# A change to a kernel

A Trainium2 kernel in Tile. Each change is traced through the code before it is run; then its result is given, and at the end why.

## The inputs

From the reference program:

~~~python
D_MODEL = 1024
BATCH = 1
SEQ = 256
DEPTH = 2
MLA_HEADS = 8
QK_NOPE = 64
QK_ROPE = 32
V_HEAD = 64
Q_LORA = 256
KV_LORA = 256
ROPE_THETA = 10000.0
ATTN_BLOCK = 128
SC_GROUPS = 8
SC_WIDTH = 512
SC_K = 3
CF_GROUPS = 8
CF_WIDTH = 512
CF_K = 31
GM_GROUPS = 4
GM_WIDTH = 512
GM_CHUNK = 128
N_BRANCH = 4
FFN_HIDDEN = -(-8 * D_MODEL // (3 * 256)) * 256
N_IN = Q_LORA + KV_LORA + QK_ROPE + 3 * SC_WIDTH + 2 * CF_WIDTH + 2 * GM_WIDTH + N_BRANCH * D_MODEL
EPS = 1e-6
kernel_name = "hybrid_gated_parallel_encoder"
_drawn_inputs = setup_inputs
def setup_inputs(seed: int = 0) -> dict:
    key = jax.random.key(seed)
    ks = iter(jax.random.split(key, 40))
    def nrm(shape, scale):
        return jax.random.normal(next(ks), shape, jnp.float32) * scale
    def gain(shape):
        return 1.0 + nrm(shape, 0.05)
    L, D = DEPTH, D_MODEL
    x = jax.random.normal(next(ks), (BATCH, SEQ, D), jnp.float32)
    offs = jax.random.randint(next(ks), (BATCH, 1), 0, SEQ, dtype=jnp.int32)
    positions = jnp.arange(SEQ, dtype=jnp.int32)[None, :] + offs
    return {
        "x": x,
        "positions": positions,
        "norm_mix_pre": gain((L, D)),
        "w_in": nrm((L, D, N_IN), D ** -0.5),
        "mla_q_norm": gain((L, Q_LORA)),
        "w_uq": nrm((L, Q_LORA, MLA_HEADS * (QK_NOPE + QK_ROPE)), Q_LORA ** -0.5),
        "mla_kv_norm": gain((L, KV_LORA)),
        "w_ukv": nrm((L, KV_LORA, MLA_HEADS * (QK_NOPE + V_HEAD)), KV_LORA ** -0.5),
        "w_o_mla": nrm((L, MLA_HEADS * V_HEAD, D), (MLA_HEADS * V_HEAD) ** -0.5),
        "sc_conv_w": nrm((L, SC_K, SC_WIDTH), SC_K ** -0.5),
        "w_o_sc": nrm((L, SC_WIDTH, D), SC_WIDTH ** -0.5),
        "cf_conv_w": nrm((L, CF_K, CF_WIDTH), CF_K ** -0.5),
        "cf_conv_b": nrm((L, CF_WIDTH), 0.02),
        "cf_ln_g": gain((L, CF_WIDTH)),
        "cf_ln_b": nrm((L, CF_WIDTH), 0.02),
        "w_o_cf": nrm((L, CF_WIDTH, D), CF_WIDTH ** -0.5),
        "gm_ln_g": gain((L, GM_WIDTH)),
        "gm_ln_b": nrm((L, GM_WIDTH), 0.02),
        "gm_ws": nrm((L, GM_GROUPS, GM_CHUNK, GM_CHUNK), GM_CHUNK ** -0.5),
        "gm_bs": 1.0 + nrm((L, GM_GROUPS, GM_CHUNK), 0.02),
        "w_o_gm": nrm((L, GM_WIDTH, D), GM_WIDTH ** -0.5),
        "gate_b": nrm((L, N_BRANCH, D), 0.02),
        "w_out": nrm((L, D, D), D ** -0.5),
        "norm_mix_post": gain((L, D)),
        "norm_ffn_pre": gain((L, D)),
        "w_ffn_in": nrm((L, D, 2 * FFN_HIDDEN), D ** -0.5),
        "w_ffn_out": nrm((L, FFN_HIDDEN, D), FFN_HIDDEN ** -0.5),
        "norm_ffn_post": gain((L, D)),
    }
def setup_inputs(seed=0):
    import zlib
    import numpy as np
    out = dict(_drawn_inputs(seed))
    spreads = {}
    factors = {'mla_q_norm': 8.0,
     'mla_kv_norm': 7.617,
     'cf_conv_b': 3.09,
     'cf_ln_b': 5.963,
     'gm_ln_b': 5.527,
     'gm_bs': 5.712,
     'gate_b': 5.902,
     'cf_ln_g': 3.222,
     'gm_ln_g': 3.612}
    for name, (base, spread) in spreads.items():
        noise = np.random.default_rng([zlib.crc32(name.encode()), seed]).standard_normal(out[name].shape)
        drawn = base * np.exp(spread * noise) if base else spread * noise
        out[name] = __import__('jax').numpy.asarray(drawn.astype(out[name].dtype))
    for name, factor in factors.items():
        out[name] = (out[name] * factor).astype(out[name].dtype)
    return out
~~~

## The kernel

This version passes the check below.

~~~python
import math
from contextlib import ExitStack
import numpy as np
import concourse.bass as bass
import concourse.tile as tile
from concourse import mybir
from concourse.masks import make_identity
from concourse._compat import with_exitstack
F32 = mybir.dt.float32
F32R = mybir.dt.float32r
I32 = mybir.dt.int32
AF = mybir.ActivationFunctionType
ALU = mybir.AluOpType
AX = mybir.AxisListType
P = 128
L = 2
D = 1024
S = 256
T = S // P
KD = D // P
H = 8
DN = 64
DR = 32
DQ = DN + DR
CFK = 31
CPAD = CFK // 2
FH = 2816
EPS = 1e-6
NCOL = 148
KG = L * NCOL
UW = 2048
ROOM = 64
LEADS = (0, 6, 9, 12, 21)
FIRST = 544
O_CQ, O_CKV, O_KR = 0, 256, 512
O_SCB, O_SCC, O_SCX = 544, 1056, 1568
O_CFA, O_CFG, O_GMU, O_GMV, O_GATE = 2080, 2592, 3104, 3616, 4128
BRANCHES = (("sc", 1), ("gm", 3), ("mla", 0), ("cf", 2))
def unit_list():
    u = []
    def add(src, r0, r1, cols):
        u.append((src, r0, r1, cols))
    kr = (list(range(0, 256)) + list(range(512, 528)) + list(range(256, 512)) + list(range(528, 544)))
    for r0, r1 in ((0, 384), (384, 768), (768, 1024)):
        add("w_in", r0, r1, kr)
    for r0 in (0, 512):
        add("w_in", r0, r0 + 512, slice(O_GMV, O_GMV + 512))
    for j in range(2):
        for o in (O_CFG, O_CFA):
            add("w_in", 0, D, slice(o + 256 * j, o + 256 * (j + 1)))
    for j in range(2):
        add("w_in", 0, D, slice(O_GMU + 256 * j, O_GMU + 256 * (j + 1)))
    add("w_uq", 0, 256, slice(0, 768))
    add("w_ukv", 0, 256, slice(0, 1024))
    for j in range(2):
        for o in (O_SCC, O_SCX):
            add("w_in", 0, D, slice(o + 256 * j, o + 256 * (j + 1)))
    for j in range(2):
        add("w_in", 0, D, slice(O_SCB + 256 * j, O_SCB + 256 * (j + 1)))
    for b, gi in BRANCHES:
        for n in range(2):
            o = O_GATE + gi * D + 512 * n
            for r0 in (0, 512):
                add("w_in", r0, r0 + 512, slice(o, o + 512))
            add("w_o_" + b, 0, 512, slice(512 * n, 512 * (n + 1)))
    for n in range(2):
        for r0 in (0, 512):
            add("w_out", r0, r0 + 512, slice(512 * n, 512 * (n + 1)))
    for o in (0, FH):
        for r0 in (0, 512):
            add("w_ffn_in", r0, r0 + 512, slice(o, o + 512))
    for j in range(2, FH // 256):
        for o in (0, FH):
            add("w_ffn_in", 0, D, slice(o + 256 * j, o + 256 * (j + 1)))
    for j in range(FH // 256):
        add("w_ffn_out", 256 * j, 256 * (j + 1), slice(0, D))
    return u
def unit_width(u):
    _, r0, r1, cols = u
    n = len(cols) if isinstance(cols, list) else cols.stop - cols.start
    return (r1 - r0) // P * n
@with_exitstack
def hybrid_encoder(ctx: ExitStack, tc: tile.TileContext, wts, x_in, pos, invf, cols, rows, wst, out):
    nc = tc.nc
    clock = [0.7]
    at = {"ACT": 0.7, "DVE": 0.7, "POOL": 0.7, "SP": 0.7}
    dma = [1.5]
    done, last, touch = {}, {}, {}
    def mark(d, r, t):
        k = d.setdefault(r[0], {})
        k[r[1:]] = max(k.get(r[1:], 0.0), t)
    def when(d, r):
        return max([t for (lo, hi), t in d.get(r[0], {}).items() if lo < r[2] and r[1] < hi], default=0.0)
    pending = {e: [] for e in at}
    seq = [0]
    nested = [0]
    opened = {}
    def isap(v):
        return hasattr(v, "tensor") and hasattr(v, "shape")
    def width(a):
        n = 1
        for d in a.shape[1:]:
            n *= d
        return n
    def region(a):
        r = a.ap[1:]
        lo = a.offset
        return a.name, lo, lo + sum(abs(st) * (n - 1) for st, n in r) + 1
    def cost_act(op, outs, ins):
        return width(outs[0]) / 1200.0 + 0.195 + 0.05 * (len(ins) > 1) + 0.19 * (len(outs) > 1)
    def cost_dve(op, outs, ins):
        sb = all(a.space == bass.MemoryType.SB for a in ins)
        n = max(width(a) for a in (*outs, *ins[:1]))
        if op in ("tensor_copy", "tensor_scalar") and sb:
            n /= 2
        return n / 960.0 + 0.16 + 0.05 * (op == "scalar_tensor_tensor")
    def cost_pool(op, outs, ins):
        return 0.57 if op == "tensor_tensor" else 0.28
    class Op:
        def ready(self):
            return max([self.since] + [when(done, v) for v in self.ins] + [when(last, v) for v in self.outs])
        def order(self):
            return (self.rank() if callable(self.rank) else self.rank), self.n
    def clashes(outs, ins):
        found = []
        for regs, writes in ((outs, True), (ins, False)):
            for n, lo, hi in regs:
                for p in touch.get(n, ()):
                    if any(m == n and a < hi and lo < b for m, a, b in (p.outs + p.ins if writes else p.outs)):
                        found.append(p)
        return found
    class Engine:
        def __init__(self, eng, key, cost):
            self.eng, self.key, self.cost = eng, key, cost
        def __getattr__(self, op):
            f = getattr(self.eng, op)
            def run(*a, **k):
                rank, then, after = k.pop("rank", 1), k.pop("then", None), k.pop("after", [])
                aps = [v for v in (*a, *k.values()) if isap(v)]
                outs = [k.get("out", aps[0])] + [k[n] for n in ("accum_out",) if n in k]
                ins = [v for v in aps if not any(v is o for o in outs)]
                o = Op()
                seq[0] += 1
                o.n, o.key, o.rank, o.then, o.left, o.since = seq[0], self.key, rank, then, True, clock[0]
                o.cost = self.cost(op, outs, ins)
                o.emit = lambda: f(*a, **k)
                o.outs, o.ins = [region(v) for v in outs], [region(v) for v in ins]
                o.deps = clashes(o.outs, o.ins) + after
                for n in {r[0] for r in o.outs + o.ins}:
                    touch.setdefault(n, []).append(o)
                pending[self.key].append(o)
                return o
            return run
    def issue(o):
        e = o.key
        o.left = False
        pending[e].remove(o)
        for n in {r[0] for r in o.outs + o.ins}:
            touch[n].remove(o)
        at[e] = t = max(at[e], o.ready()) + o.cost
        for r in o.outs:
            mark(done, r, t + 0.08)
        for r in o.outs + o.ins:
            mark(last, r, t)
        o.emit()
        if o.then:
            o.then(t)
    def event(until):
        best = None
        for e, ops in pending.items():
            if not ops or at[e] > until:
                continue
            free = [(max(o.ready(), at[e]), o) for o in ops if not any(d.left for d in o.deps)]
            if not free:
                continue
            t = min(f[0] for f in free)
            if t <= until and (best is None or t < best[0]):
                best = t, min((o for f, o in free if f <= t + 0.01), key=Op.order)
        if best is None:
            return False
        issue(best[1])
        return True
    def pump(until):
        while event(until):
            pass
    def urge(ops):
        for o in ops:
            if o.left and o.rank != -1:
                o.rank = -1
                urge(o.deps)
    def flush(ops):
        if any(o.left for o in ops):
            urge(ops)
            t = clock[0]
            while any(o.left for o in ops):
                t += 0.1
                pump(t)
    class Tensor:
        def step(self, out, ins, us):
            regs, to = [region(v) for v in ins], region(out)
            flush(clashes([to], regs))
            if not nested[0]:
                t = max(when(done, r) for r in regs)
                while clock[0] + 0.15 < t:
                    clock[0] += 0.1
                    pump(clock[0])
                    poll()
            t = max([clock[0], opened.get(out.name, 0.0)] + [when(done, r) for r in regs])
            clock[0] = t + us
            mark(done, to, t + us + 0.18)
            mark(last, to, t + us + 0.18)
            for r in regs:
                mark(last, r, t + us)
            pump(clock[0])
        def matmul(self, out, lhsT, rhs, **k):
            n = width(out)
            self.step(out, (lhsT, rhs), n / 2400.0 + 0.0133 if rhs.dtype == F32R else n / 600.0 + 0.006 if n > 64 else 0.14)
            nc.tensor.matmul(out, lhsT, rhs, **k)
        def transpose(self, out, in_, identity):
            self.step(out, (in_,), 0.109 if clock[0] > 9.0 else 0.171)
            nc.tensor.transpose(out=out, in_=in_, identity=identity)
    act, dve, pool, sp, pe = Engine(nc.scalar, "ACT", cost_act), Engine(nc.vector, "DVE", cost_dve), Engine(nc.gpsimd, "POOL", cost_pool), Engine(nc.sync, "SP", lambda *a: 0.1), Tensor()
    cp = ctx.enter_context(tc.tile_pool(name="cp", bufs=1))
    wp = ctx.enter_context(tc.tile_pool(name="wp", bufs=1))
    sb = ctx.enter_context(tc.tile_pool(name="sb", bufs=1))
    ps = ctx.enter_context(tc.tile_pool(name="ps", bufs=1, space=bass.MemoryType.PSUM))
    B_RAW, B_HI, B_SLOT, B_BIG, B_GAIN = 4, 5, 25, 2, 2
    WARM = 16
    STEP = 7.0
    NEAR = 0
    FAST = -0.5
    cnt = [0]
    def nm(s):
        cnt[0] += 1
        return f"{s}_{cnt[0]}"
    def slot(dt=F32, s="s"):
        return sb.tile([P, 512], dt, tag="s", name=nm(s), bufs=B_SLOT)
    def big(s="h"):
        return sb.tile([P, D], F32, tag="big", name=nm(s), bufs=B_BIG)
    def small(n, s="c"):
        return sb.tile([P, n], F32, tag=f"c{n}", name=nm(s), bufs=6 if n < 8 else 4)
    rings = {"pb": [], "psd": []}
    held = set()
    def oldest(tag):
        return next(b for b in rings[tag] if b not in held)
    def psum(tag, s, hold):
        b = ps.tile([P, 512], F32, tag=tag, name=nm(s), bufs=4)
        n = b[:, 0:1].name
        if len(rings[tag]) == 4:
            old = oldest(tag)
            rings[tag].remove(old)
            flush(list(touch.get(old, ())))
            opened[n] = max(last.get(old, {}).values(), default=0.0) + 0.05
        rings[tag].append(n)
        if hold:
            held.add(n)
        return b
    def bank(s="pb", hold=False):
        return psum("pb", s, hold)
    def sbank(s="psd", hold=False):
        return psum("psd", s, hold)
    def load(dst, src, after=0.0):
        nc.sync.dma_start(dst, src)
        n = 4.0 * width(dst) * dst.shape[0]
        dma[0] = max(dma[0], clock[0] + 1.0, after + 1.0) + n / 400e3 + 0.15
        mark(done, region(dst), dma[0] + 1.8)
    units = unit_list()
    widths = [unit_width(u) for u in units]
    offs = [0]
    for w in widths:
        offs.append(offs[-1] + w)
    NU = len(units)
    stands = [u for u in range(NU) if units[u][2] - units[u][1] == D]
    leads = {stands[k] for k in LEADS}
    def phase(i):
        u = i % NU
        return (2 if u in leads else 1 if u in stands else 0) * ROOM // 4
    class Weights:
        def __init__(self):
            self.nd = self.ns = self.n = self.nf = 0
            self.raw, self.parts = {}, {}
        def load(self, i, t=0.0):
            l, u = divmod(i, NU)
            w, after = widths[u], t
            t = wp.tile([P, UW], F32, tag="raw", name=nm("raw"), bufs=B_RAW)
            o = (l * offs[-1] + offs[u]) * P
            src = wts[o : o + w * P].rearrange("(p w) -> p w", w=w)
            step = FIRST if i == 0 else w
            for c in range(0, w, step):
                load(t[:, c : c + step], src[:, c : c + step], after)
            self.raw[i] = t
        def split(self, i):
            w = widths[i % NU]
            both = wp.tile([P, 2 * UW + ROOM], F32R, tag="hl", name=nm("hl"), bufs=B_HI)
            at0 = phase(i)
            h, lo = both[:, at0 : at0 + UW], both[:, UW + at0 : 2 * UW + at0]
            raw = self.raw.pop(i)
            step = FIRST if i == 0 else 1024
            self.parts[i] = (h, lo)
            spans = [(c, min(w, c + step)) for c in range(0, w, step)]
            def rank():
                return 0 if i <= self.n + NEAR else 3
            for c, e in spans:
                act.copy(h[:, c:e], raw[:, c:e], rank=rank)
                dve.tensor_tensor(lo[:, c:e], raw[:, c:e], h[:, c:e], op=ALU.subtract, rank=rank, then=self.more if e == w else None)
        def more(self, t=0.0):
            if self.nd < L * NU:
                self.load(self.nd, t)
                self.nd += 1
                self.fill()
        def fill(self):
            while self.ns < min(self.nf + B_HI, self.nd):
                self.ns += 1
                self.split(self.ns - 1)
        def use(self, n):
            i = self.n
            self.n += 1
            while i not in self.parts:
                flush(list(pending["DVE"][:1]))
            w = widths[i % NU]
            return tuple(a[:, :w].rearrange("p (k n) -> p k n", n=n) for a in self.parts.pop(i))
        def free(self, n=1):
            self.nf += n
            self.fill()
    W = Weights()
    def split(hi, lo, src, rank=1):
        act.copy(hi, src, rank=rank)
        dve.tensor_tensor(lo, src, hi, op=ALU.subtract, rank=rank)
    def group(o, terms, first=True, last=True):
        n = len(terms)
        for i, (lh, ll, rh, rl) in enumerate(terms):
            pe.matmul(o, lh, rh, start=(first and i == 0), stop=False)
            pe.matmul(o, lh, rl, start=False, stop=False)
            pe.matmul(o, ll, rh, start=False, stop=(last and i == n - 1))
            poll()
    def transposes(o, ins, rows_out=P):
        for j, a in enumerate(ins):
            pe.transpose(out=o[:rows_out, j * P : (j + 1) * P], in_=a, identity=ident)
    mhalf = cp.tile([P, 2], F32, name="mhalf")
    pool.memset(mhalf, -0.5)
    warm = cp.tile([P, 2], F32, name="warm")
    act.activation(warm, mhalf, AF.Gelu_apprx_tanh)
    def rstd_of(r, ms, eps=EPS, rank=1):
        pool.tensor_scalar(r, ms, eps, None, op0=ALU.add, rank=rank)
        pool.tensor_tensor(r, r, mhalf[:, : ms.shape[-1]], op=ALU.pow, rank=rank)
    x = cp.tile([P, T, D], F32, name="x")
    def gain(l, i):
        g = sb.tile([P, D], F32, tag="gain", name=nm("gain"), bufs=B_GAIN)
        load(g, rows[l : l + 1, i * D : (i + 1) * D].partition_broadcast(P))
        return g
    def brow(l, i):
        g = slot(s="brow")
        o = 4 * D + 512 * i
        load(g, rows[l : l + 1, o : o + 512].partition_broadcast(P))
        return g
    def gate_row(l, gi, n):
        g = slot(s="brow")
        o = 4 * D + 4 * 512 + D * gi + 512 * n
        load(g, rows[l : l + 1, o : o + 512].partition_broadcast(P))
        return g
    for c in (slice(0, 512), slice(512, D)):
        load(x[:, 0, c], x_in[0:P, c])
    cos = cp.tile([P, T, 16], F32, name="cos")
    sin = cp.tile([P, T, 16], F32, name="sin")
    g_col = cos[:, 0, :KD]
    nc.scalar.dma_start(g_col, cols[:, KG : KG + KD])
    mark(done, region(g_col), 3.4)
    g_wide = sb.tile([P, D], F32, tag="gain", name="g_wide", bufs=B_GAIN).rearrange("p (k n) -> p k n", n=P)
    for j in range(2):
        k = slice(4 * j, 4 * j + 4)
        dve.tensor_copy(g_wide[:, k, :], g_col[:, k].rearrange("p (k o) -> p k o", o=1).broadcast_to([P, 4, P]))
    for _ in range(2):
        W.load(W.nd)
        W.nd += 1
    load(x[:, 1, :], x_in[P : 2 * P, :])
    for _ in range(2):
        W.load(W.nd)
        W.nd += 1
    qk0 = brow(0, 0)
    ident = cp.tile([P, P], F32, name="ident")
    make_identity(nc, ident)
    colt = cp.tile([P, L, NCOL], F32, name="colt")
    hcol = cp.tile([P, L, 124], F32, name="hcol")
    pii = sb.tile([P, T], I32, tag="pii", name="pii")
    fr = small(16, "fr")
    def tables():
        load(colt, cols[:, :KG].rearrange("p (l n) -> p l n", n=NCOL))
        for t in range(T):
            load(pii[:, t : t + 1], pos[0, t * P : (t + 1) * P].rearrange("(p o) -> p o", o=1))
        load(fr, invf)
    def rope_tables():
        pi = small(T, "pi")
        dve.tensor_copy(pi, pii)
        ang = small(T * 16, "ang")
        n = small(T * 16, "n")
        for t in range(T):
            dve.tensor_scalar(ang[:, t * 16 : (t + 1) * 16], fr, pi[:, t : t + 1], None, op0=ALU.mult)
        magic = 12582912.0
        dve.tensor_scalar(n, ang, float(np.float32(1.0 / (2 * math.pi))), None, op0=ALU.mult)
        dve.tensor_scalar(n, n, magic, None, op0=ALU.add)
        dve.tensor_scalar(n, n, magic, None, op0=ALU.subtract)
        c1 = 6.28125
        c2 = math.floor((2 * math.pi - c1) * 2**20) / 2**20
        c3 = 2 * math.pi - c1 - c2
        for c in (c1, c2, c3):
            dve.scalar_tensor_tensor(ang, n, -c, ang, op0=ALU.mult, op1=ALU.add)
        lim = 3.1415925
        dve.tensor_scalar(ang, ang, lim, -lim, op0=ALU.min, op1=ALU.max)
        act.activation(sin.rearrange("p t f -> p (t f)"), ang, AF.Sin)
        dve.scalar_tensor_tensor(n, ang, -1.0, ang, op0=ALU.mult, op1=ALU.max)
        dve.tensor_scalar(n, n, -1.0, math.pi / 2, op0=ALU.mult, op1=ALU.add)
        act.activation(cos.rearrange("p t f -> p (t f)"), n, AF.Sin)
    hth = cp.tile([P, T, KD, P], F32R, name="hth")
    htl = cp.tile([P, T, KD, P], F32R, name="htl")
    def pre_norm(t, g):
        h = big()
        ss = small(2)
        s1 = small(1)
        r = small(1)
        for j in range(2):
            c = slice(512 * j, 512 * (j + 1))
            act.activation(h[:, c], x[:, t, c], AF.Square, scale=D ** -0.5, accum_out=ss[:, j : j + 1], rank=FAST)
            if j == 0:
                pool.tensor_scalar(s1, ss[:, 0:1], EPS, None, op0=ALU.add, rank=FAST)
        rstd_of(r, ss[:, 1:2], s1, rank=FAST)
        if callable(g):
            g = g()
        for j in range(2):
            c = slice(512 * j, 512 * (j + 1))
            dve.scalar_tensor_tensor(h[:, c], x[:, t, c], r, g[j] if isinstance(g, list) else g[:, c], op0=ALU.mult, op1=ALU.mult, rank=FAST)
        def turn():
            for j in range(2):
                yield need(h)
                b = sbank()
                transposes(b, [h[:, 512 * j + P * k : 512 * j + P * (k + 1)] for k in range(4)])
                bv = b.rearrange("p (k n) -> p k n", n=P)
                split(hth[:, t, 4 * j : 4 * j + 4, :], htl[:, t, 4 * j : 4 * j + 4, :], bv, FAST)
        return turn()
    def post_norm(t, banks, g, store=False):
        y = big()
        ss = small(2)
        s1 = small(1)
        r = small(1)
        for j in range(2):
            c = slice(512 * j, 512 * (j + 1))
            sq = slot(s="sq")
            q = act.activation(sq, banks[j], AF.Square, scale=D ** -0.5, accum_out=ss[:, j : j + 1], rank=FAST)
            if j == 0:
                pool.tensor_scalar(s1, ss[:, 0:1], EPS, None, op0=ALU.add, rank=FAST)
            dve.tensor_tensor(y[:, c], banks[j], g[:, c], op=ALU.mult, rank=FAST, after=[q])
        rstd_of(r, ss[:, 1:2], s1, rank=FAST)
        for j in range(2):
            c = slice(512 * j, 512 * (j + 1))
            dve.scalar_tensor_tensor(x[:, t, c], y[:, c], r, x[:, t, c], op0=ALU.mult, op1=ALU.add, rank=FAST)
            if store:
                sp.dma_start(out[t * P : (t + 1) * P, c], x[:, t, c])
    pre = {}
    def ht(t, k):
        return hth[:, t, k, :], htl[:, t, k, :]
    def b_unit():
        wh, wl = W.use(256)
        b = bank()
        for f in range(2):
            c = slice(f * P, (f + 1) * P)
            o = b[:, f * S : (f + 1) * S].rearrange("p (t n) -> p t n", n=P)
            group(o, [(wh[:, k, c], wl[:, k, c], hth[:, :, k, :], htl[:, :, k, :]) for k in range(KD)])
        W.free()
        return b
    waiting = []
    order = [0]
    def need(*aps, after=0.0):
        return clock[0] + after, aps
    def start(g):
        order[0] += 1
        waiting.append([order[0], g, (0.0, ())])
        return g
    def ready(w):
        due, aps = w[2]
        if due > clock[0]:
            return False
        for a in aps:
            if when(done, region(a)) > clock[0] or clashes((), [region(a)]):
                return False
        if len(rings["psd"]) < 4:
            return True
        b = oldest("psd")
        return not touch.get(b) and max(last.get(b, {}).values(), default=0.0) <= clock[0]
    def poll():
        nested[0] += 1
        moved = True
        while moved:
            moved = False
            for w in list(waiting):
                if ready(w):
                    w[2] = next(w[1], None)
                    if w[2] is None:
                        waiting.remove(w)
                    moved = True
                    break
        nested[0] -= 1
    def drain(g):
        nested[0] += 1
        for w in waiting:
            if w[1] is g:
                waiting.remove(w)
                for _ in g:
                    pass
                break
        nested[0] -= 1
    rope_done = []
    def ft2(t):
        return t.rearrange("p (f n) -> p f n", f=2)
    def layer(l):
        cw = hcol[:, l, 0:124].rearrange("p (f k) -> p f k", k=CFK)
        cfb = colt[:, l, 124:128]
        cfg_, cfbb = colt[:, l, 128:132], colt[:, l, 132:136]
        scw = colt[:, l, 136:148].rearrange("p (f k) -> p f k", k=3)
        ops = {}
        qc = [slot(F32R, "cth") for _ in range(2)]
        ql = [slot(F32R, "ctl") for _ in range(2)]
        vn = []
        krs = []
        def mla_pre(t, b0, b1):
            ss = small(2)
            r = small(2)
            cn = slot(s="cn")
            kr = small(DR, "kr")
            for j, b in enumerate((b0, b1)):
                act.activation(cn[:, 256 * j : 256 * (j + 1)], b[:, :256], AF.Square, scale=1.0 / 16, accum_out=ss[:, j : j + 1])
                act.copy(kr[:, 16 * j : 16 * (j + 1)], b[:, 256:272])
            rstd_of(r, ss)
            for j, b in enumerate((b0, b1)):
                c = slice(256 * j, 256 * (j + 1))
                dve.scalar_tensor_tensor(cn[:, c], b[:, :256], r[:, j : j + 1], norm_qk[:, c], op0=ALU.mult, op1=ALU.mult)
            krs.append(kr)
            return cn
        def mla_tr(t, cn):
            yield need(cn)
            b = sbank()
            transposes(b, [cn[:, P * k : P * (k + 1)] for k in range(4)])
            for j in range(2):
                o = slice(t * P, (t + 1) * P)
                split(ft2(qc[j])[:, :, o], ft2(ql[j])[:, :, o], b[:, 256 * j : 256 * (j + 1)].rearrange("p (f n) -> p f n", f=2))
        def layer_stats(src):
            st = small(6, "st")
            mv = small(2, "mv")
            r = small(1)
            dve.bn_stats(st, src)
            dve.bn_aggr(mv, st)
            rstd_of(r, mv[:, 1:2])
            return mv, r
        def gm_pre(t, b):
            gv = slot(s="gv")
            act.activation(gv, b, AF.Gelu_apprx_tanh)
            mv, r = layer_stats(gv)
            dve.scalar_tensor_tensor(gv, gv, mv[:, 0:1], gm[0], op0=ALU.subtract, op1=ALU.mult)
            dve.scalar_tensor_tensor(gv, gv, r, gm[1], op0=ALU.mult, op1=ALU.add)
            vn.append(gv)
        ua, uv = [], []
        norm_qk = brow(l, 0) if l else qk0
        gm = []
        def gm_rows():
            gm.extend(brow(l, i) for i in (1, 2, 3))
            gm.append(slot(s="wst"))
            load(gm[3], wst[l])
        trs = []
        def compressed(t):
            drain(pre[t])
            bs = [bank(), bank()]
            for u in range(3):
                if t == 0:
                    ua.append(W.use(544))
                wh, wl = ua[u]
                ks = range(3 * u, min(KD, 3 * u + 3))
                for p in range(3):
                    for k in ks:
                        a, w = (ht(t, k)[p == 1], (wh, wl)[p == 2])
                        for n in range(2):
                            c = slice(272 * n, 272 * (n + 1))
                            pe.matmul(bs[n][:, :272], a, w[:, k % 3, c], start=(k == 0 and p == 0), stop=(k == KD - 1 and p == 2))
                        poll()
                if t == T - 1:
                    W.free()
            trs.append(start(mla_tr(t, mla_pre(t, *bs))))
        def gated(t):
            b = bank()
            for u in range(2):
                if t == 0:
                    uv.append(W.use(512))
                group(b, [ht(t, 4 * u + k) + (uv[u][0][:, k, :], uv[u][1][:, k, :]) for k in range(4)], u == 0, u == 1)
                if t == T - 1:
                    W.free()
            gm_pre(t, b)
        steps = [(compressed, t) for t in range(T)] + [(gated, t) for t in range(T)]
        if l == 0:
            first()
            for f, t in steps:
                if f is gated and t == 0:
                    gm_rows()
                    tables()
                f(t)
        else:
            gm_rows()
            for f, t in steps[::2] + steps[1::2]:
                f(t)
        if not rope_done:
            dve.tensor_scalar(hcol, colt[:, :, 0:124], 0.5, None, op0=ALU.mult)
            rope_done.append(True)
            rope_tables()
        zc = [slot(s="zc") for _ in range(2)]
        yc = [slot(s="yc") for _ in range(2)]
        for j in range(2):
            b = b_unit()
            th = slot(s="th")
            act.activation(th, b, AF.Tanh, scale=0.5)
            b = b_unit()
            dve.scalar_tensor_tensor(zc[j], th, 1.0, b, op0=ALU.add, op1=ALU.mult)
        def split_op(name, j, src):
            hi, lo = slot(F32R, name + "h"), slot(F32R, name + "l")
            split(hi, lo, src)
            ops[name][j] = (ft2(hi), ft2(lo))
        def cf_gen():
            ops["cf"] = [None, None]
            for j in range(2):
                y = ft2(yc[j])
                for f in range(2):
                    ff = 2 * j + f
                    act.activation(y[:, f, :], ft2(zc[j])[:, f, :], AF.Identity, bias=cfb[:, ff : ff + 1], scale=cw[:, ff, CPAD : CPAD + 1])
            for k in range(CFK):
                if k == CPAD:
                    continue
                a, e = max(0, CPAD - k), min(S, S + CPAD - k)
                for j in range(2):
                    y = ft2(yc[j])
                    for f in range(2):
                        ff = 2 * j + f
                        dve.scalar_tensor_tensor(y[:, f, a:e], ft2(zc[j])[:, f, a + k - CPAD : e + k - CPAD], cw[:, ff, k : k + 1], y[:, f, a:e], op0=ALU.mult, op1=ALU.add, rank=2)
            so = [slot(s="cfo") for _ in range(2)]
            xns = []
            for t in range(T):
                yield need(*yc)
                tt = slice(t * P, (t + 1) * P)
                b = sbank()
                transposes(b, [ft2(yc[f // 2])[:, f % 2, tt] for f in range(4)])
                mv, r = layer_stats(b)
                xn = slot(s="xn")
                dve.tensor_scalar(xn, b, mv[:, 0:1], r, op0=ALU.subtract, op1=ALU.mult)
                xns.append(xn)
            for t in range(T):
                yield need(xns[t])
                tt = slice(t * P, (t + 1) * P)
                b = sbank()
                transposes(b, [xns[t][:, P * f : P * (f + 1)] for f in range(4)])
                for f in range(4):
                    act.activation(ft2(so[f // 2])[:, f % 2, tt], b[:, P * f : P * (f + 1)], AF.Silu, bias=cfbb[:, f : f + 1], scale=cfg_[:, f : f + 1])
            for j in range(2):
                split_op("cf", j, so[j])
        g_cf = start(cf_gen())
        ug = []
        for j in range(2):
            b = b_unit()
            u = slot(s="gu")
            act.activation(u, b, AF.Gelu_apprx_tanh)
            ug.append(u)
        def gm_gen():
            ops["gm"] = [None, None]
            for j in range(2):
                yield need(*vn, gm[3])
                b = sbank()
                for gi in range(2):
                    g = 2 * j + gi
                    for t in range(T):
                        o = gi * S + t * P
                        pe.matmul(b[:, o : o + P], vn[t][:, g * P : (g + 1) * P], gm[3][:, g * P : (g + 1) * P], start=True, stop=True)
                y = slot(s="gy")
                bsb = gm[2][:, 256 * j : 256 * (j + 1)].rearrange("p (g n) -> p g n", g=2)
                for t in range(T):
                    tt = slice(t * P, (t + 1) * P)
                    dve.tensor_tensor(ft2(y)[:, :, tt], ft2(b)[:, :, tt], bsb, op=ALU.add)
                dve.tensor_tensor(y, y, ug[j], op=ALU.mult)
                split_op("gm", j, y)
        g_gm = start(gm_gen())
        for g in trs:
            drain(g)
        uqh, uql = W.use(768)
        qs, kss, vs = [], [], []
        def q3(a):
            return a[:, :384].rearrange("p (h d) -> p h d", d=DQ)
        def rope(dst1, dst2, r1, r2, c, s):
            n = 1
            for d in r1.shape[1:]:
                n *= d
            tmp = slot(s="rt")
            tv = [tmp[:, n * i : n * (i + 1)] for i in range(4)]
            if len(r1.shape) == 3:
                tv = [a.rearrange("p (h d) -> p h d", d=16) for a in tv]
            dve.tensor_tensor(tv[0], r1, c, op=ALU.mult)
            dve.tensor_tensor(tv[1], r2, s, op=ALU.mult)
            dve.tensor_tensor(tv[2], r2, c, op=ALU.mult)
            dve.tensor_tensor(tv[3], r1, s, op=ALU.mult)
            dve.tensor_tensor(dst1, tv[0], tv[1], op=ALU.subtract)
            dve.tensor_tensor(dst2, tv[2], tv[3], op=ALU.add)
        def ct(j, t, k):
            c = slice(t * P, (t + 1) * P)
            return ft2(qc[j])[:, k, c], ft2(ql[j])[:, k, c]
        for t in range(T):
            q = []
            for n in range(2):
                b = bank()
                c = slice(384 * n, 384 * (n + 1))
                group(b[:, :384], [ct(0, t, k) + (uqh[:, k, c], uql[:, k, c]) for k in range(2)])
                qq = slot(s="q")
                act.copy(qq[:, :384], b[:, :384])
                q.append(qq)
            qs.append(q)
        W.free()
        ukh, ukl = W.use(1024)
        for t in range(T):
            ks = [slot(s="k") for _ in range(2)]
            v = slot(s="v")
            for n in range(2):
                b = bank()
                c = slice(512 * n, 512 * (n + 1))
                group(b, [ct(1, t, k) + (ukh[:, k, c], ukl[:, k, c]) for k in range(2)])
                bv = b.rearrange("p (h d) -> p h d", d=2 * DN)
                act.copy(q3(ks[n])[:, :, 0:DN], bv[:, :, 0:DN])
                act.copy(v[:, 256 * n : 256 * (n + 1)].rearrange("p (h d) -> p h d", d=DN), bv[:, :, DN:])
            kss.append(ks)
            vs.append(v)
        W.free()
        def mla_gen():
            ops["mla"] = [None, None]
            scale = DQ ** -0.5
            for t in range(T):
                kr = krs[t]
                cb = cos[:, t : t + 1, :].broadcast_to([P, 4, 16])
                sb_ = sin[:, t : t + 1, :].broadcast_to([P, 4, 16])
                for n in range(2):
                    q = q3(qs[t][n])
                    rope(q[:, :, 64:80], q[:, :, 80:96], q[:, :, 64:80], q[:, :, 80:96], cb, sb_)
                kk = small(DR, "kk")
                rope(kk[:, 0:16], kk[:, 16:32], kr[:, 0:16], kr[:, 16:32], cos[:, t, :], sin[:, t, :])
                for n in range(2):
                    dve.tensor_copy(q3(kss[t][n])[:, :, 64:96], kk.rearrange("p (o d) -> p o d", o=1).broadcast_to([P, 4, DR]))
            kT = []
            for hp in range(4):
                yield need(kss[0][hp // 2], kss[1][hp // 2])
                b = sbank()
                transposes(b, [q3(kss[t][hp // 2])[:, 2 * (hp % 2) + j, :] for j in range(2) for t in range(T)], DQ)
                s = slot(s="kT")
                act.copy(s[:DQ, :], b[:DQ, :])
                kT.append(s[:DQ, :].rearrange("p (h n) -> p h n", h=2))
            qT = {}
            for t in range(T):
                for hh in range(2):
                    yield need(qs[t][hh])
                    b = sbank()
                    transposes(b, [q3(qs[t][hh])[:, j, :] for j in range(4)], DQ)
                    s = slot(s="qT")
                    act.copy(s[:DQ, :], b[:DQ, :])
                    for j in range(4):
                        qT[t, 4 * hh + j] = s[:DQ, P * j : P * (j + 1)]
            oT = [[slot(F32R, "oth") for _ in range(2)], [slot(F32R, "otl") for _ in range(2)]]
            sums, avs, pts, outs = {}, {}, {}, {}
            def scores(t, hp):
                if hp == 0:
                    sums[t] = small(H, "sums")
                yield need(qT[t, 2 * hp], kT[hp])
                b = sbank()
                for j in range(2):
                    pe.matmul(b[:, S * j : S * (j + 1)], qT[t, 2 * hp + j], kT[hp][:, j, :], start=True, stop=True)
                mx = small(2, "mx")
                dve.reduce_max(mx, ft2(b), axis=AX.X, negate=True)
                pool.tensor_scalar(mx, mx, scale, None, op0=ALU.mult)
                p = slot(s="p")
                for j in range(2):
                    act.activation(p[:, S * j : S * (j + 1)], b[:, S * j : S * (j + 1)], AF.Exp, bias=mx[:, j : j + 1], scale=scale, accum_out=sums[t][:, 2 * hp + j : 2 * hp + j + 1])
                pts[t, hp] = p
            def turn(t, hp):
                p = pts[t, hp]
                yield need(p)
                b = sbank()
                transposes(b, [p[:, P * i : P * (i + 1)] for i in range(4)])
                pt = slot(s="pt")
                act.copy(pt, b)
                pts[t, hp] = pt
            def values(t, hp):
                if hp == 0:
                    avs[t] = sbank("av", True)
                av, pt = avs[t], pts[t, hp]
                yield need(pt)
                for j in range(2):
                    h = 2 * hp + j
                    for kc in range(T):
                        i = 2 * j + kc
                        pe.matmul(av[:, DN * h : DN * (h + 1)], pt[:, P * i : P * (i + 1)], vs[kc][:, DN * h : DN * (h + 1)], start=(kc == 0), stop=(kc == T - 1))
                    yield need()
                if hp == 3:
                    rs = small(H, "rs")
                    dve.reciprocal(rs, sums[t])
                    o = slot(s="o")
                    dve.tensor_tensor(o.rearrange("p (h d) -> p h d", d=DN), av.rearrange("p (h d) -> p h d", d=DN), rs.rearrange("p (h o) -> p h o", o=1).broadcast_to([P, H, DN]), op=ALU.mult)
                    outs[t] = o
                    held.discard(av.name)
            def finish(t, hp):
                if hp == 3:
                    yield need(outs[t])
                    b = sbank()
                    transposes(b, [outs[t][:, P * i : P * (i + 1)] for i in range(4)])
                    for j in range(2):
                        c = slice(t * P, (t + 1) * P)
                        split(ft2(oT[0][j])[:, :, c], ft2(oT[1][j])[:, :, c], b[:, 256 * j : 256 * (j + 1)].rearrange("p (f n) -> p f n", f=2))
            steps = [(t, hp) for t in range(T) for hp in range(4)]
            for i in range(len(steps) + 3):
                begun = clock[0]
                for d, f in ((3, finish), (2, values), (1, turn), (0, scores)):
                    if 0 <= i - d < len(steps):
                        yield from f(*steps[i - d])
                yield need(after=max(0.0, begun + STEP - clock[0]))
            for j in range(2):
                ops["mla"][j] = (ft2(oT[0][j]), ft2(oT[1][j]))
        g_mla = start(mla_gen())
        ops["sc"] = [None, None]
        ysc = []
        for j in range(2):
            b = b_unit()
            c = slot(s="scc")
            act.copy(c, b)
            b = b_unit()
            z = slot(s="zs")
            dve.tensor_tensor(z, c, b, op=ALU.mult)
            y = slot(s="scy")
            for f in range(2):
                ff = 2 * j + f
                yf = ft2(y)[:, f, :]
                zf = ft2(z)[:, f, :]
                act.activation(yf, zf, AF.Copy, scale=scw[:, ff, 1:2])
                for k, a, e in ((0, 1, S), (2, 0, S - 1)):
                    dve.scalar_tensor_tensor(yf[:, a:e], zf[:, a + k - 1 : e + k - 1], scw[:, ff, k : k + 1], yf[:, a:e], op0=ALU.mult, op1=ALU.add)
            ysc.append(y)
        for j in range(2):
            b = b_unit()
            o = slot(s="sco")
            dve.tensor_tensor(o, b, ysc[j], op=ALU.mult)
            split_op("sc", j, o)
        g_post = gain(l, 1)
        ms = {(t, n): slot(s="m") for n in range(2) for t in range(T)}
        mh = [slot(F32R, "mh") for _ in range(4)]
        ml = [slot(F32R, "ml") for _ in range(4)]
        def m_turn(t, n):
            yield need(ms[t, n])
            tt = slice(t * P, (t + 1) * P)
            b = sbank()
            transposes(b, [ms[t, n][:, P * i : P * (i + 1)] for i in range(4)])
            for j in range(2):
                hi, lo = ft2(mh[2 * n + j])[:, :, tt], ft2(ml[2 * n + j])[:, :, tt]
                src = b[:, 256 * j : 256 * (j + 1)].rearrange("p (f n) -> p f n", f=2)
                act.mul(hi, src, 0.5)
                dve.scalar_tensor_tensor(lo, src, 0.5, hi, op0=ALU.mult, op1=ALU.subtract)
        side = {"gm": g_gm, "mla": g_mla, "cf": g_cf}
        turns = {}
        for bi, (name, gi) in enumerate(BRANCHES):
            for n in range(2):
                gb = gate_row(l, gi, n)
                bs = [bank() for _ in range(T)]
                for u in range(2):
                    wh, wl = W.use(512)
                    for t in range(T):
                        group(bs[t], [ht(t, 4 * u + k) + (wh[:, k, :], wl[:, k, :]) for k in range(4)], u == 0, u == 1)
                    W.free()
                gts = []
                for t in range(T):
                    gt = slot(s="gt")
                    dve.tensor_tensor(gt, bs[t], gb, op=ALU.add)
                    act.activation(gt, gt, AF.Tanh, scale=0.5)
                    gts.append(gt)
                if n == 0 and name in side:
                    drain(side[name])
                wh, wl = W.use(512)
                op = ops[name]
                for t in range(T):
                    tt = slice(t * P, (t + 1) * P)
                    b = bank()
                    group(b, [(op[k // 2][0][:, k % 2, tt], op[k // 2][1][:, k % 2, tt], wh[:, k, :], wl[:, k, :]) for k in range(4)])
                    m = ms[t, n]
                    if bi == 0:
                        dve.scalar_tensor_tensor(m, gts[t], 1.0, b, op0=ALU.add, op1=ALU.mult)
                    else:
                        dve.scalar_tensor_tensor(gts[t], gts[t], 1.0, b, op0=ALU.add, op1=ALU.mult)
                        dve.tensor_tensor(m, m, gts[t], op=ALU.add)
                    if bi == 3:
                        turns[t, n] = start(m_turn(t, n))
                W.free()
        g_ffn = gain(l, 2)
        wo = [W.use(512) for _ in range(4)]
        for t in range(T):
            tt = slice(t * P, (t + 1) * P)
            bs = [bank() for _ in range(2)]
            for u in range(2):
                drain(turns[t, u])
                for n in range(2):
                    wh, wl = wo[2 * n + u]
                    group(bs[n], [(ft2(mh[2 * u + k // 2])[:, k % 2, tt], ft2(ml[2 * u + k // 2])[:, k % 2, tt], wh[:, k, :], wl[:, k, :]) for k in range(4)], u == 0, u == 1)
                    if t == T - 1:
                        W.free()
            post_norm(t, bs, g_post)
            pre[t] = start(pre_norm(t, g_ffn))
        fh, fl, fts = [], [], []
        def f_turn(t, f, hs, ls):
            tt = slice(t * P, (t + 1) * P)
            n = 2 * len(hs)
            yield need(f)
            b = sbank()
            transposes(b, [f[:, P * i : P * (i + 1)] for i in range(n)])
            for j in range(len(hs)):
                split(ft2(hs[j])[:, :, tt], ft2(ls[j])[:, :, tt], b[:, 256 * j : 256 * (j + 1)].rearrange("p (f n) -> p f n", f=2))
        def hidden(n):
            hs, ls = [slot(F32R, "fh") for _ in range(n)], [slot(F32R, "fl") for _ in range(n)]
            fh.extend(hs)
            fl.extend(ls)
            return hs, ls
        hs, ls = hidden(2)
        wf = [W.use(512) for _ in range(4)]
        for t in range(T):
            drain(pre[t])
            bs = []
            for n in range(2):
                b = bank()
                for u in range(2):
                    wh, wl = wf[2 * n + u]
                    group(b, [ht(t, 4 * u + k) + (wh[:, k, :], wl[:, k, :]) for k in range(4)], u == 0, u == 1)
                    if t == T - 1:
                        W.free()
                bs.append(b)
            f = slot(s="f")
            act.activation(f, bs[0], AF.Silu)
            dve.tensor_tensor(f, f, bs[1], op=ALU.mult)
            fts.append(start(f_turn(t, f, hs, ls)))
        for j in range(2, FH // 256):
            b = b_unit()
            f = slot(s="f")
            act.activation(f, b, AF.Silu)
            b = b_unit()
            dve.tensor_tensor(f, f, b, op=ALU.mult)
            hs, ls = hidden(1)
            split(hs[0], ls[0], f)
        g_post = gain(l, 3)
        g_next = gain(l + 1, 0) if l + 1 < L else None
        NF = FH // 256
        TAIL = 4
        acc = [[(bank if t == 0 else sbank)("acc", True) for _ in range(2)] for t in range(T)]
        def ffn_out(t, j, w, ns=(0, 1)):
            tt = slice(t * P, (t + 1) * P)
            for k in range(2):
                lh, ll = ft2(fh[j])[:, k, tt], ft2(fl[j])[:, k, tt]
                st, sp = (j == 0 and k == 0), (j == NF - 1 and k == 1)
                for n in ns:
                    c = slice(512 * n, 512 * (n + 1))
                    o = acc[t][n]
                    pe.matmul(o, lh, w[0][:, k, c], start=st, stop=False)
                    pe.matmul(o, lh, w[1][:, k, c], start=False, stop=False)
                    pe.matmul(o, ll, w[0][:, k, c], start=False, stop=sp)
                    poll()
        for j in range(NF - TAIL):
            w = W.use(D)
            for t in range(T):
                if j < 2:
                    drain(fts[t])
                ffn_out(t, j, w)
            W.free()
        for g in fts:
            drain(g)
        wt = [W.use(D) for _ in range(TAIL)]
        for t in range(T):
            for n in range(2):
                for j in range(TAIL):
                    ffn_out(t, NF - TAIL + j, wt[j], (n,))
                    if t == T - 1 and n == 1:
                        W.free()
            post_norm(t, acc[t], g_post, g_next is None)
            held.difference_update(b.name for b in acc[t])
            if g_next is not None:
                pre[t] = start(pre_norm(t, g_next))
    g_pre = [sbank("g", True) for _ in range(2)]
    def warmed():
        wb = bank("warm")
        def warm(n):
            for _ in range(n):
                pe.transpose(out=wb[:, :P], in_=ident, identity=ident)
        warm(WARM)
        for j in range(2):
            transposes(g_pre[j], [g_wide[:, 4 * j + k, :] for k in range(4)])
        warm(WARM // 2)
        return g_pre
    def first():
        W.nf = 1 - B_HI
        W.fill()
        pre[0] = start(pre_norm(0, warmed))
        drain(pre[0])
        W.free(B_HI - 1)
        pre[1] = start(pre_norm(1, g_pre))
        held.difference_update(b.name for b in g_pre)
    for l in range(L):
        layer(l)
    pump(1e9)
def kernel(**inputs):
    import concourse.bacc as _bacc
    import concourse.tile as _tile
    from concourse import mybir as _mybir
    from concourse.bass_utils import run_bass_kernel_spmd as _run
    a = {k: np.asarray(v) for k, v in inputs.items()}
    src = dict(a)
    def load(dst, src):
        nc.sync.dma_start(dst, src)
    units = unit_list()
    parts = []
    for l in range(L):
        for name, r0, r1, cols in units:
            w = src[name][l][r0:r1, cols]
            parts.append(w.reshape(-1, P, w.shape[1]).transpose(1, 0, 2).reshape(-1))
    wts = np.concatenate(parts)
    def colmajor(v):
        return v.reshape(-1, P).T
    cl = []
    for l in range(L):
        cl.append(a["cf_conv_w"][l].reshape(CFK, 4, P).transpose(2, 1, 0).reshape(P, -1))
        cl.append(colmajor(a["cf_conv_b"][l]))
        cl.append(colmajor(a["cf_ln_g"][l]))
        cl.append(colmajor(a["cf_ln_b"][l]))
        cl.append(a["sc_conv_w"][l].reshape(3, 4, P).transpose(2, 1, 0).reshape(P, -1))
    cl.append(colmajor(a["norm_mix_pre"][0]))
    rows = [
        np.concatenate([a["norm_mix_pre"][l], a["norm_mix_post"][l], a["norm_ffn_pre"][l], a["norm_ffn_post"][l],
                        a["mla_q_norm"][l], a["mla_kv_norm"][l], a["gm_ln_g"][l], a["gm_ln_b"][l], a["gm_bs"][l].reshape(-1), a["gate_b"][l].reshape(-1)])
        for l in range(L)
    ]
    inv = np.float32(10000.0) ** (-np.arange(0, DR, 2, dtype=np.float32) / np.float32(DR))
    host = {
        "wts": wts,
        "x": a["x"].reshape(S, D),
        "positions": a["positions"],
        "inv_freq": np.broadcast_to(inv.astype(np.float32), (P, 16)),
        "cols": np.concatenate(cl, axis=1),
        "rows": np.stack(rows),
        "wst": a["gm_ws"].transpose(0, 3, 1, 2).reshape(L, P, 512),
    }
    nc = _bacc.Bacc("TRN2", target_bir_lowering=False, num_devices=1)
    arrays, args = {}, []
    for name, v in host.items():
        v = np.ascontiguousarray(v)
        arrays[f"in_{name}_dram"] = v
        args.append(nc.dram_tensor(f"in_{name}_dram", v.shape, _mybir.dt.from_np(v.dtype), kind="ExternalInput").ap())
    o = nc.dram_tensor("out_0_dram", (S, D), F32, kind="ExternalOutput").ap()
    with _tile.TileContext(nc) as tc, tc.manual_schedule(engines={_mybir.EngineType.PE, _mybir.EngineType.SP, _mybir.EngineType.Activation, _mybir.EngineType.DVE, _mybir.EngineType.Pool}):
        hybrid_encoder(tc, *args, o)
    r = _run(nc, [arrays], core_ids=[0])
    return r.results[0]["out_0_dram"].reshape(1, S, D)
~~~

## The check

Each version is built for the chip and then run in the instruction-level simulator with its race detector on. The run must end, and the outputs must be finite and agree with the reference within bounds. A version can fail by a data race, a semaphore race, a deadlock, NaN or inf, wrong values, a read of memory that it has not written, or a refusal by the build. The simulator fills memory that was never written with NaN and refuses most reads of bytes that still belong to an earlier tile. Tile gives a tile its slot at its first write; tiles of one tag take their slots in the order in which the code first writes them, while other ready work may be reordered; a deadlock over slots is found when the kernel is built. The race detector takes semaphore waits and drains, with what follows from them, as order. Queue order serves between TensorE's matmuls and transposes, except in the row-tile case below; on another engine it does not order a compute instruction's write after an earlier compute instruction's read, whatever the distance. It also counts as data races, when nothing orders them, two engines on one PSUM bank and 32-partition quadrant, reads included; two matmuls from different row tiles of one tiling mode into one bank and quadrant; and two Pool instructions in which different Q7 cores both read or both write the same 16 partitions, the cores being counted from each operand's start partition. A wait on an engine's compute instruction covers its earlier compute instructions. Most reads of SBUF or PSUM bytes last written under another tensor's name are refused, padding included.

## Change 1, to the kernel above

~~~diff
--- before.py
+++ after.py
@@ -30,7 +30,7 @@
 KG = L * NCOL
 UW = 2048
 ROOM = 64
-LEADS = (0, 6, 9, 12, 21)
+LEADS = (0, 12)
 FIRST = 544
 O_CQ, O_CKV, O_KR = 0, 256, 512
 O_SCB, O_SCC, O_SCX = 544, 1056, 1568
@@ -50,13 +50,13 @@
             add("w_in", 0, D, slice(o + 256 * j, o + 256 * (j + 1)))
     for j in range(2):
         add("w_in", 0, D, slice(O_GMU + 256 * j, O_GMU + 256 * (j + 1)))
-    add("w_uq", 0, 256, slice(0, 768))
-    add("w_ukv", 0, 256, slice(0, 1024))
     for j in range(2):
         for o in (O_SCC, O_SCX):
             add("w_in", 0, D, slice(o + 256 * j, o + 256 * (j + 1)))
     for j in range(2):
         add("w_in", 0, D, slice(O_SCB + 256 * j, O_SCB + 256 * (j + 1)))
+    add("w_uq", 0, 256, slice(0, 768))
+    add("w_ukv", 0, 256, slice(0, 1024))
     for b, gi in BRANCHES:
         for n in range(2):
             o = O_GATE + gi * D + 512 * n
@@ -662,6 +662,29 @@
             u = slot(s="gu")
             act.activation(u, b, AF.Gelu_apprx_tanh)
             ug.append(u)
+        ops["sc"] = [None, None]
+        ysc = []
+        for j in range(2):
+            b = b_unit()
+            c = slot(s="scc")
+            act.copy(c, b)
+            b = b_unit()
+            z = slot(s="zs")
+            dve.tensor_tensor(z, c, b, op=ALU.mult)
+            y = slot(s="scy")
+            for f in range(2):
+                ff = 2 * j + f
+                yf = ft2(y)[:, f, :]
+                zf = ft2(z)[:, f, :]
+                act.activation(yf, zf, AF.Copy, scale=scw[:, ff, 1:2])
+                for k, a, e in ((0, 1, S), (2, 0, S - 1)):
+                    dve.scalar_tensor_tensor(yf[:, a:e], zf[:, a + k - 1 : e + k - 1], scw[:, ff, k : k + 1], yf[:, a:e], op0=ALU.mult, op1=ALU.add)
+            ysc.append(y)
+        for j in range(2):
+            b = b_unit()
+            o = slot(s="sco")
+            dve.tensor_tensor(o, b, ysc[j], op=ALU.mult)
+            split_op("sc", j, o)
         def gm_gen():
             ops["gm"] = [None, None]
             for j in range(2):
@@ -820,29 +843,6 @@
             for j in range(2):
                 ops["mla"][j] = (ft2(oT[0][j]), ft2(oT[1][j]))
         g_mla = start(mla_gen())
-        ops["sc"] = [None, None]
-        ysc = []
-        for j in range(2):
-            b = b_unit()
-            c = slot(s="scc")
-            act.copy(c, b)
-            b = b_unit()
-            z = slot(s="zs")
-            dve.tensor_tensor(z, c, b, op=ALU.mult)
-            y = slot(s="scy")
-            for f in range(2):
-                ff = 2 * j + f
-                yf = ft2(y)[:, f, :]
-                zf = ft2(z)[:, f, :]
-                act.activation(yf, zf, AF.Copy, scale=scw[:, ff, 1:2])
-                for k, a, e in ((0, 1, S), (2, 0, S - 1)):
-                    dve.scalar_tensor_tensor(yf[:, a:e], zf[:, a + k - 1 : e + k - 1], scw[:, ff, k : k + 1], yf[:, a:e], op0=ALU.mult, op1=ALU.add)
-            ysc.append(y)
-        for j in range(2):
-            b = b_unit()
-            o = slot(s="sco")
-            dve.tensor_tensor(o, b, ysc[j], op=ALU.mult)
-            split_op("sc", j, o)
         g_post = gain(l, 1)
         ms = {(t, n): slot(s="m") for n in range(2) for t in range(T)}
         mh = [slot(F32R, "mh") for _ in range(4)]
~~~

### Trace

1. Hunks in diff order.
- `LEADS` becomes `(0, 12)`: the start offset inside tag `hl`.
- `unit_list`: `w_uq` and `w_ukv` move behind the six shortconv units, changing weight order.
- The shortconv block is inserted after `ug`, before `gm_gen`: tags `s`, `pb`, weight units, `ops["sc"]`.
- The same block is deleted after `g_mla = start(mla_gen())`.

2. Does a changed phase leave a tile or overlap halves? `phase` returns 0, 16 or 32. `both` is 2*2048+64 = 4160 wide. At 32, `h` is 32..2080 and `lo` is 2080..4128. At 16, they are 16..2064 and 2064..4112. Stand indices are 0–3 cf, 4–5 gmu, 6–11 sc and 12–29 ffn; removing `w_uq` from between does not renumber them. Only written columns are returned, by `a[:, :w]`. Closed by `4160`.

3. Does each `W.use` still meet its own unit? The new list is cf 4, gmu 2, scc0, scx0, scc1, scx1, scb0, scb1, uq, ukv, then branches. The code is cf `b_unit` four times, gmu twice, then in the new block c,z,c,z and two more, then `W.use(768)`, `W.use(1024)`. Within j=0 the first unit is `O_SCC` and the second `O_SCX`, matching `c` and `z`. Widths are 8*256=2048, 2*768=1536 and 2*1024=2048. The host packs through the same `unit_list()`, and `offs` is built from it. Values agree.

4. Are names bound before use? `split_op` is defined before `cf_gen`, hence above the new block. `scw` is a view of `colt`, loaded by `tables()` in layer 0 before the first `gated`; all layers' columns arrive in that load. `ops["sc"]` is read first in branch `sc`. `gm_gen` closes over `vn`, `gm`, `ug`, all unchanged. `y` is written whole per f by ACT before the DVE taps: k=0 covers 1..256 from z 0..255, k=2 covers 0..255 from z 1..256. No unwritten read.

5. Do operands remain legal? DVE `tensor_tensor(z, c, b)` has one PSUM input; `tensor_tensor(o, b, ysc[j])` likewise. The Trainium skill's PSUM page limits a VectorE instruction to one PSUM tensor input, which holds. Pool gets no new operand.

6. Can PSUM banks be reused early? `b_unit` takes tag `pb`, 4 deep. Per unit f=0 and f=1 use disjoint columns, one group finishing before the next starts. `psum` flushes the old bank's queued readers. Generator work uses `psd`, where `av` is held only in MLA, now wholly after the block. Tile orders the engines. Closed by `flush(list(touch.get(old, ())))`.

7. Is anything drained late? `trs` remain drained before `W.use(768)`; `g_gm` and `g_mla` are drained at their branches. `mla_tr` can now finish during the sc units through `poll()`. Weight buffers: each use is followed by `W.free()`, so 4 `hl` slots suffice as the order is consistent.

8. Do 25 slots of tag `s` hold? During the sc block: qc/ql 4, vn 2, gm 4, ug 2, zc/yc 4 = 16. At the second output: ysc[1], sco, and four hi/lo = 22. It fits.

9. At the end of `w_ukv`: qc[1]/ql[1] 2, sc 4, zc/yc 4, gm results 4, qs 4, kss 4, vs 2 = 24. If gm has not finished, its inputs add pressure, but `gm_gen` starts before `w_uq` and `poll()` runs it there. It fits narrowly.

10. Branch sc beside MLA: qs/qT 4, kss/kT 4 (plus one in passing), vs 2, sc 4, gm 4, cf 4 = 22, then gate row 1, `gts` 2 and `ms` 2 in the second n. This exceeds 25 momentarily. Is it a cycle? Slots come back from the sc operands through TensorE output groups, which need banks read by the previous n's DVE operations and weights, not the new `gts`. Up to four weight units are split ahead. Such a wait can therefore resolve; a cycle would require an ACT or DVE write without a slot standing ahead of the `w_o_sc` split. Issue times under the cost model decide this; no such order can be established from the lines. This remains open as a possible D.

11. Forecast: data order, values, operand rules and weight order close. The riskiest access is the first write of `gt` and `kT` under slot pressure, for which `drain` and the sc release through TensorE provide a way out. A pass is somewhat likelier; a slot deadlock found in the build is the main alternative.

Verdict before the run: it passes the check (chance of passing: 57 in 100).

### Result

The version deadlocked.

~~~text
DeadlockException: Deadlock detected!
Tile gt_190_1510 (needed by I-1564, InstTensorTensor from kernel.py::146) is waiting for a slot of tag 's' of pool 'sb' (bufs=25); all of that tag's slots are held by brow_174_1406, brow_195_1559, gmh_135_1287, gmh_139_1296, gml_136_1288, gml_140_1297, gt_189_1509, k_149_1339, k_150_1340, k_155_1365, k_156_1366, q_141_1302, q_143_1313, q_145_1325, q_147_1337, sch_123_1204, sch_129_1271, scl_124_1205, scl_130_1272, v_151_1341, v_157_1367, yc_77_480, yc_78_481, zc_75_478, zc_76_479.
Tile raw_198_1576 (needed by I-1577, InstDMACopy from kernel.py::263) is waiting for a slot of tag 'raw' of pool 'wp' (bufs=4); all of that tag's slots are held by raw_154_1357, raw_185_1429, raw_187_1472, raw_192_1519.
Tile pb_197_1562 (needed by I-1583, InstMatmult from kernel.py::218) is waiting for a slot of tag 'pb' of pool 'ps' (bufs=4); all of that tag's slots are held by pb_176_1409, pb_191_1511, pb_193_1529, pb_196_1561.
If the tiles on a line above must be live at the same time, raise bufs= for their tag or give some of them another tag.
  line 1054, in kernel: with _tile.TileContext(nc) as tc, tc.manual_schedule(engines={_mybir.EngineType.PE, _mybir.EngineType.SP, _mybir.EngineType.Activation, _mybir.EngineType.DVE, _mybir.EngineType.Pool}):
~~~

## Trying a fix

Line one lists 25 holders of tag s: q 4, k 4, v 2, gm 4, sch/scl 4, zc/yc 4, brow_174, brow_195, gt_189. gt_190 belongs to gate n=0, t=1. Its queued DVE add is the last reader of brow_174, but load() emits brow_195, the next row, at once and takes slot 25. The DVE work that ends q, k, zc and gt_189 likely stands behind that add. The raw and pb lines are the jam further on. Moving shortconv ahead of w_uq set it off: MLA no longer advances beside it. B_SLOT looks unable to grow: the pools total about 207 KiB. A repair can take demand off the tag. Gate rows fit the idle gain tiles, ms the idle big tiles; ms would overrun next at n=1. Unsplit gm results save two more until their branch.

~~~diff
--- before.py
+++ after.py
@@ -354,8 +354,8 @@
         load(g, rows[l : l + 1, o : o + 512].partition_broadcast(P))
         return g
-    def gate_row(l, gi, n):
-        g = slot(s="brow")
-        o = 4 * D + 4 * 512 + D * gi + 512 * n
-        load(g, rows[l : l + 1, o : o + 512].partition_broadcast(P))
+    def gate_row(l, gi):
+        g = sb.tile([P, D], F32, tag="gain", name=nm("grow"), bufs=B_GAIN)
+        o = 4 * D + 4 * 512 + D * gi
+        load(g, rows[l : l + 1, o : o + D].partition_broadcast(P))
         return g
     for c in (slice(0, 512), slice(512, D)):
@@ -702,5 +702,5 @@
                     dve.tensor_tensor(ft2(y)[:, :, tt], ft2(b)[:, :, tt], bsb, op=ALU.add)
                 dve.tensor_tensor(y, y, ug[j], op=ALU.mult)
-                split_op("gm", j, y)
+                ops["gm"][j] = y
         g_gm = start(gm_gen())
         for g in trs:
@@ -844,6 +844,6 @@
                 ops["mla"][j] = (ft2(oT[0][j]), ft2(oT[1][j]))
         g_mla = start(mla_gen())
-        g_post = gain(l, 1)
-        ms = {(t, n): slot(s="m") for n in range(2) for t in range(T)}
+        mb = [big("m") for _ in range(T)]
+        ms = {(t, n): mb[t][:, 512 * n : 512 * (n + 1)] for n in range(2) for t in range(T)}
         mh = [slot(F32R, "mh") for _ in range(4)]
         ml = [slot(F32R, "ml") for _ in range(4)]
@@ -861,6 +861,7 @@
         turns = {}
         for bi, (name, gi) in enumerate(BRANCHES):
+            grow = gate_row(l, gi)
             for n in range(2):
-                gb = gate_row(l, gi, n)
+                gb = grow[:, 512 * n : 512 * (n + 1)]
                 bs = [bank() for _ in range(T)]
                 for u in range(2):
@@ -877,4 +878,7 @@
                 if n == 0 and name in side:
                     drain(side[name])
+                    if name == "gm":
+                        for j in range(2):
+                            split_op("gm", j, ops["gm"][j])
                 wh, wl = W.use(512)
                 op = ops[name]
@@ -892,4 +896,5 @@
                         turns[t, n] = start(m_turn(t, n))
                 W.free()
+        g_post = gain(l, 1)
         g_ffn = gain(l, 2)
         wo = [W.use(512) for _ in range(4)]
@@ -904,4 +909,6 @@
                     if t == T - 1:
                         W.free()
+            for g in turns.values():
+                drain(g)
             post_norm(t, bs, g_post)
             pre[t] = start(pre_norm(t, g_ffn))
~~~

Tag s now holds 20 before the gates; two gt and two MLA temporaries make 24, since rows and ms no longer count. The two gain tiles serve alternate branches, and g_post loads after them. Draining every m_turn before post_norm puts the last reads of both big tiles ahead of y and h. The remaining risk is a later pile-up of cf, oT, gm and gt near 25 slots, or a DVE wait that the cost model does not see. Chance of passing: 66 in 100.

The patched version passed the check.

The run confirms that the freed slots end the deadlock; the patched version was not run on a chip. It cures the fault for the check and keeps the moved block. Both gain tiles are idle there only because `g_post` is loaded later: it held one. The `pb` line is not merely the jam further on: `pb_197` is a link of the ring. What stands behind the add was a guess. Given up: split gm operands early, and overlap of the t=1 turns with the first `post_norm`. No run tested each hunk alone.

## Why change 1 failed

The rule comes from the settled Tile behaviour: a tile takes its slot at its first write, and only releases that do not themselves wait on that write can supply it. `load` calls `nc.sync.dma_start` at once, while the engine wrappers queue in `pending`. Before the change, six `b_unit` calls between `g_mla = start(mla_gen())` and the gates let MLA and cf advance through `poll()`.

On a chip. The build stops while the instructions are being ordered, so no program exists and nothing reaches a chip.

The trace in hindsight. Step 10 went wrong. It counted 22 and saw 25 exceeded, then said the sc output groups need banks read by earlier operations, "not the new `gts`". That holds for those groups, but the ring closes at the gate banks before them: two gate banks and two output banks fill the four of `pb`, and the next n's second gate bank reuses the one that the second `gt` add reads. The output groups that would free the sc operands stand behind that bank on TensorE, so the way out that steps 10 and 11 saw through TensorE waits on the `gt` itself. It also placed the excess in the second n's `gts` and `ms`. The first n's row and two `gts` already make 25, and the second n's row is the 26th.

What was not checked was emission order: `psum` forces old readers out only when a bank is reused, after the next row has been loaded. Step 10 did name the slot deadlock as open, and step 9's 24 adds up. Step 11's `drain` offers no way out: the sc branch drains nothing, since `side` has no `sc`. Step 7 also misnames the weight slots: tag `hl` has `B_HI`, 5, and the 4 is `B_RAW`; the result does not turn on it.

The patched version shows that room for the rows and `ms` was there in the tags `gain` and `big`, and with the `gm` results left unsplit until their branch the new order can stand.

To carry over. When a block that gave background generators time to run is moved ahead of them, count the shared tag's live tiles at the next code, including rows that are loaded at once. If the sum passes `bufs`, follow the write left without a slot to what only it would free, here a PSUM bank, and look for tiles of other tags that stand idle there.
